# A change to a kernel

A Trainium2 kernel in Tile. Each change is traced through the code before it is run; then its result is given, and at the end why.

## The inputs

From the reference program:

~~~python
D_MODEL = 1024
BATCH = 1
SEQ = 1024
DEPTH = 1
DEC_BATCH = 8
DEC_SEQ = 8
PAST_LEN = 2048
PAGE_SIZE = 128
N_HEADS = 8
QK_NOPE = 64
QK_ROPE = 32
V_DIM = 64
Q_LORA = 256
KV_LORA = 256
MLA_WIDTH = N_HEADS * V_DIM
ATTN_SCALE = 1.0 / math.sqrt(QK_NOPE + QK_ROPE)
ROPE_BASE = 10000.0
Q_BLOCK = 128
LRU_WIDTH = 512
LRU_BLOCKS = 8
LRU_BLOCK = LRU_WIDTH // LRU_BLOCKS
CONV_W = 4
LRU_C = 8.0
EPS = 1e-6
IN_WIDTHS = (Q_LORA, KV_LORA, QK_ROPE, MLA_WIDTH, LRU_WIDTH, LRU_WIDTH, D_MODEL, D_MODEL)
IN_COLS = sum(IN_WIDTHS)
kernel_name = 'hybrid_mla_rglru_decode_step'
~~~

The reference program's inputs, by name, type and shape:

~~~text
x_prompt: float32 [1, 1024, 1024]
x_sample: float32 [8, 8, 1024]
c_prompt: float32 [1, 1024]
c_sample: float32 [8, 1024]
cache_ckv: float32 [1, 160, 128, 256]
cache_kpe: float32 [1, 160, 128, 32]
state_conv: float32 [1, 8, 3, 512]
state_lru: float32 [1, 8, 512]
page_table: int32 [8, 16]
ada_w: float32 [1, 1024, 3072]
ada_b: float32 [1, 3072]
norm_w: float32 [1, 1024]
w_in: float32 [1, 1024, 4128]
q_norm_w: float32 [1, 256]
kv_norm_w: float32 [1, 256]
w_uq: float32 [1, 256, 8, 96]
w_uk: float32 [1, 256, 8, 64]
w_uv: float32 [1, 256, 8, 64]
conv_w: float32 [1, 4, 512]
conv_b: float32 [1, 512]
lru_wa: float32 [1, 8, 64, 64]
lru_ba: float32 [1, 512]
lru_wx: float32 [1, 8, 64, 64]
lru_bx: float32 [1, 512]
lru_lambda: float32 [1, 512]
w_oa: float32 [1, 512, 1024]
w_ob: float32 [1, 512, 1024]
w_out: float32 [1, 1024, 1024]
final_norm_w: float32 [1024]
~~~

## The kernel

This version passes the check below. Parts that the changes do not touch are left out, as marked.

~~~python
import math
from contextlib import ExitStack
import concourse.bass as bass
import concourse.tile as tile
from concourse import bass_utils, mybir
from concourse._compat import with_exitstack
from concourse.masks import make_identity
F32 = mybir.dt.float32
F32R = mybir.dt.float32r
BF16 = mybir.dt.bfloat16
I32 = mybir.dt.int32
AF = mybir.ActivationFunctionType
OP = mybir.AluOpType
AX = mybir.AxisListType
PSUM = bass.MemoryType.PSUM
P = 128
D = 1024
NP = 1024
NB, NT = 8, 8
NS = NB * NT
N = NP + NS
KC = D // P
H = 8
PAGES = 16
EPS = 1e-6
SCALE = 1.0 / math.sqrt(96.0)
NEG = -1e30
GRP = [(0, 364), (364, 362), (726, 362)]
NU = 3 + NP + NB * 11
NC = NU - 3
CGRP = [(0, 372), (372, 370), (742, 370)]
V_BSH, V_BSC, V_NW, V_QW, V_CW, V_CB, V_BA, V_BX, V_LAM, V_H0, V_ST = 0, 8, 16, 24, 26, 42, 46, 50, 54, 58, 90
V_ALL = V_ST + 4 * 24
C_SEL, C_SELP, C_SELS, C_SELF, C_SUB, C_ALL = 0, 16, 144, 272, 400, 401
@with_exitstack
def trunk_step(ctx: ExitStack, tc: tile.TileContext, a, o):
    nc = tc.nc
    V, S, G, T = nc.vector, nc.scalar, nc.gpsimd, nc.tensor
    def f(ap):
        return ap.bitcast(F32)
    def split(hi, lo, src):
        S.copy(hi, src)
        V.tensor_tensor(lo, src, f(hi), OP.subtract)
    def mm3(out, lhs, rhs, start, stop):
        T.matmul(out, lhs[0], rhs[0], start=start, stop=False)
        T.matmul(out, lhs[0], rhs[1], start=False, stop=False)
        T.matmul(out, lhs[1], rhs[0], start=False, stop=stop)
    def pool(stack, name, bufs=1, **kw):
        return stack.enter_context(tc.tile_pool(name=name, bufs=bufs, reuse_waits="tile", **kw))
    const = pool(ctx, "const")
    state = pool(ctx, "state", 4)
    dram = ctx.enter_context(tc.tile_pool(name="dram", bufs=1, space=bass.MemoryType.DRAM))
    g_dram = dram.tile([20, P, N], F32, name="g_dram")
    vec = const.tile([P, V_ALL], F32, name="vec")
    cst = const.tile([P, C_ALL], F32, name="cst")
    sgs = const.tile([P, D], F32, name="sgs")
# ... lines 57 to 60 left out
    ident = const.tile([P, P], F32, name="ident")
    make_identity(nc, ident)
    ident_b = const.tile([P, P], BF16, name="ident_b")
    V.tensor_copy(ident_b, ident)
    ident_r = const.tile([P, P], F32R, name="ident_r")
    V.tensor_copy(ident_r, ident)
    ones = const.tile([P, P], F32, name="ones")
    V.memset(ones, 1.0)
    mneg = const.tile([P, P], BF16, name="mneg")
    V.memset(mneg, 0.0)
    G.affine_select(mneg, mneg, pattern=[[-1, P]], compare_op=OP.is_ge, fill=NEG, base=0, channel_multiplier=1)
    nhalf = const.tile([P, 1], F32, name="nhalf")
    V.memset(nhalf, -0.5)
    epst = const.tile([P, 1], F32, name="epst")
    V.memset(epst, EPS)
    rk = const.tile([P, 9, 64], F32, name="rk")
    kvw = const.tile([P, 256], F32, name="kvw")
    kpn = const.tile([P, 8, 64], F32, name="kpn")
    ats = const.tile([P, 4, NS], F32, name="ats")
    def rms_pow(out, ss, width, tmp):
        n = out.shape[0]
        G.tensor_scalar(tmp, ss, 1.0 / width, EPS, OP.mult, OP.add)
        G.tensor_tensor(out, tmp, nhalf[:n], OP.pow)
    L = [state.tile([P, NU], F32, name=f"L{c}", tag="L") for c in range(4)]
    with ExitStack() as px_:
        hp = pool(px_, "hp", side="right")
        wp = pool(px_, "wp", 2, side="right")
        hh = [hp.tile([P, N], F32R, name=f"hh{k}") for k in range(KC)]
        hl = [hp.tile([P, N], F32R, name=f"hl{k}") for k in range(KC)]
        def weights(src):
            whi = wp.tile([P, KC, P], F32R, name="whi")
            wlo = wp.tile([P, KC, P], F32R, name="wlo")
            for j in range(2):
                raw = wp.tile([P, KC // 2, P], F32, name="wraw", bufs=3)
                nc.sync.dma_start(raw, src[:, 4 * j:4 * j + 4])
                split(whi[:, 4 * j:4 * j + 4], wlo[:, 4 * j:4 * j + 4], raw)
            return whi, wlo
        def u_evac(c, ps, g):
            s, n = GRP[g]
            m = min(n, NP - s)
            S.copy(L[c][:, 3 + s:3 + s + m], ps[:, :m])
            if m < n:
                S.copy(L[c][:, 3 + NP:].rearrange("p (b t) -> p b t", b=NB)[:, :, 3:],
                       ps[:, m:n].rearrange("p (b t) -> p b t", b=NB))
        with ExitStack() as pb:
# ... lines 106 to 108 left out
            sc = p1.tile([P, KC, 32], F32, name="sc", bufs=1)
            S.activation(sc, cT, AF.Sigmoid)
            V.tensor_tensor(sc, sc, cT, OP.mult)
            bsc1 = p1.tile([P, 8], F32, name="bsc1", bufs=1)
            V.tensor_scalar(bsc1, vec[:, V_BSC:V_BSC + 8], 1.0, None, OP.add)
            aff = p1.tile([P, KC, 2, 16], F32, name="aff", bufs=1)
            def ada(src):
                aw = p1.tile([P, KC, 256], F32, name="aw")
                nc.sync.dma_start(aw, src)
                ps = px.tile([P, 256], F32, name="pada", tag="px")
                for j in range(KC):
                    t = j % 4
                    T.matmul(ps[32 * t:32 * t + 32, :], sc[:, j, :], aw[:, j, :], start=j < 4, stop=j >= 4)
                return ps
            xs = []
            for i in range(9):
                n = P if i < 8 else NS
                x = p1.tile([P, D], F32, name=f"x{i}", bufs=1)
                nc.scalar.dma_start(x[:n], a["xp"][i * P:(i + 1) * P] if i < 8 else a["xs"])
                sq = p1.tile([P, D], F32, name="sq", bufs=1)
                st = p1.tile([P, 4], F32, name="st", bufs=4)
# ... lines 130 to 134 left out
            pu = [[pj.tile([P, 512], F32, name=f"pu{c}{g}", tag="pj") for g in range(3)] for c in range(2)]
            for k in range(KC):
# ... lines 137 to 139 left out
                sa = p1.tile([P, 256], F32, name="sa")
                S.copy(sa, pa_)
                pt_ = px.tile([P, 2, 16], F32, name="padt", tag="px")
# ... lines 143 to 147 left out
                h = p1.tile([P, N], F32, name="h", bufs=1)
                for j in range(3):
                    n = 512 if j < 2 else NS
                    pt_ = px.tile([P, 512], F32, name="pxt", tag="px")
                    for i in range(4 if j < 2 else 1):
                        m = P if j < 2 else NS
                        T.transpose(pt_[:, i * P:i * P + m], xs[4 * j + i][:m, k * P:(k + 1) * P], ident[:m, :m])
                    hs = h[:, j * 512:j * 512 + n]
                    if j == 0:
                        V.tensor_scalar(hs, pt_, aff[:, k, 1, 0:1], aff[:, k, 0, 0:1], OP.mult, OP.add)
                    elif j == 1:
                        S.activation(hs, pt_, AF.Identity, bias=aff[:, k, 0, 0:1], scale=aff[:, k, 1, 0:1])
                    else:
                        h3 = hs.rearrange("p (b t) -> p b t", b=NB)
                        V.tensor_tensor(h3, pt_[:, :n].rearrange("p (b t) -> p b t", b=NB),
# ... lines 163 to 179 left out
        def bank(name, dtype=F32, shape=(P, 512)):
            return pc.tile(list(shape), dtype, name=name, tag="pc")
        def project(ct, groups=GRP):
            w = weights(a["w_in"][ct])
            for g, (s, n) in enumerate(groups):
                ps = pj.tile([P, 512], F32, name="pj", tag="pj")
                for k in range(KC):
                    mm3(ps[:, :n], [x[:, k, :] for x in w], [hh[k][:, s:s + n], hl[k][:, s:s + n]],
                        k == 0, k == KC - 1)
                yield g, s, n, ps
        with ExitStack() as pd:
            cc = pool(pd, "cc")
            smask = cc.tile([P, NB, 64], BF16, name="smask")
            nc.gpsimd.dma_start(smask, a["smask"])
            isel = cc.tile([P, P], BF16, name="isel")
# ... lines 195 to 198 left out
            pt = cc.tile([P, NB], I32, name="pt")
            nc.sync.dma_start(pt, a["pt"])
            idx = cc.tile([P, 5, NB], I32, name="idx")
# ... lines 202 to 204 left out
            cnew = cc.tile([NS, 512], F32R, name="cnew")
            knew = cc.tile([NS, 64], F32R, name="knew")
            ctn = cc.tile([P, 2, 2, NS], F32R, name="ctn")
            ktn = cc.tile([P, NS], F32R, name="ktn")
            V.memset(f(ktn[64:128]), 0.0)
            qa = cc.tile([P, 2, H, NS], F32, name="qa")
            qr = cc.tile([P, H, NS], F32, name="qr")
            ol = cc.tile([P, 2, H, NS], F32, name="ol")
            def kv_finish(i, m, ps, tmp_pool):
                tk = slice(i * P, i * P + m)
                sq = tmp_pool.tile([P, 256], F32, name="kvsq")
                st = tmp_pool.tile([P, 4], F32, name="kst", bufs=2)
                S.activation(sq[:m], ps[:m, :256], AF.Square, accum_out=st[:m, 0:1])
                rms_pow(st[:m, 2:3], st[:m, 0:1], 256, st[:m, 1:2])
                ck = tmp_pool.tile([P, 256], F32, name="ck", bufs=3)
                kn = kpn[:, i, :] if i < 8 else tmp_pool.tile([P, 64], F32, name="kn")
                V.scalar_tensor_tensor(ck[:m], ps[:m, :256], st[:m, 2:3], kvw[:m], OP.mult, OP.mult)
                kp = tmp_pool.tile([P, 64], F32, name="kp", bufs=2)
# ... lines 223 to 231 left out
            with ExitStack() as pq:
# ... lines 233 to 235 left out
                for k in range(KC):
                    raw = kq.tile([P, 576], F32, name="kqr", bufs=2)
                    nc.sync.dma_start(raw, a["w_kvq"][k])
                    w = [kq.tile([P, 576], F32R, name=f"kq{x}{k}") for x in "hl"]
# ... lines 240 to 256 left out
                sq = kq.tile([P, 256], F32, name="kvsq")
                st = kq.tile([P, 4], F32, name="kst", bufs=2)
# ... lines 259 to 262 left out
                qln = [kq.tile([P, 2, NS], F32R, name=f"qln{x}") for x in "hl"]
# ... lines 264 to 268 left out
                qta = kq.tile([NS, H, P], F32, name="qta")
                qtb = kq.tile([NS, H, P], F32, name="qtb")
                cos, sin = [rk[:NS, 8, 32 * j:32 * j + 32].rearrange("p r -> p () r").to_broadcast((NS, 4, 32))
                            for j in range(2)]
                for q in range(2):
                    hs = slice(4 * q, 4 * q + 4)
                    wq = [kq.tile([P, 4, 2, P], F32R, name=f"wq{x}") for x in "hl"]
                    for h in range(4):
                        raw = kq.tile([P, 2, P], F32, name="kqr", bufs=2)
# ... lines 278 to 282 left out
                    t1 = kq.tile([NS, 2, 4, 32], F32, name="qt1")
# ... lines 284 to 290 left out
                qn = [kq.tile([P, H, NS], F32R, name=f"qn{x}") for x in "hl"]
# ... lines 292 to 299 left out
                for j in range(2):
                    wk = [kq.tile([P, H, P], F32R, name=f"wk{x}", tag=f"wq{x}") for x in "hl"]
                    for q in range(2):
                        raw = kq.tile([P, 4, P], F32, name="kqr", bufs=2)
# ... lines 304 to 309 left out
            with ExitStack() as pq:
                p2 = pool(pq, "p2")
                lam = vec[:, V_LAM:V_LAM + 4]
                sp = p2.tile([P, 8], F32, name="sp")
                sw = p2.tile([P, 6, 4], F32, name="sw")
# ... lines 315 to 329 left out
                for c in range(4):
                    U = L[c]
# ... lines 332 to 335 left out
                    cv = p2.tile([P, 9, 3], F32, name="cv", bufs=2)
# ... lines 337 to 340 left out
                    uc = p2.tile([P, NU], F32, name="uc", bufs=2)
# ... lines 342 to 345 left out
                    for q in range(2):
                        raw = p2.tile([P, P], F32, name="gwr", bufs=2)
                        nc.sync.dma_start(raw, a["gate_w"][q, c])
                        w = [p2.tile([P, P], F32R, name=f"gw{x}", bufs=4) for x in "hl"]
                        split(w[0], w[1], raw)
                        gw.append(w)
                    r = p2.tile([P, NU], F32, name="r", bufs=2)
                    gi = p2.tile([P, NU], F32, name="gi", bufs=2)
                    for s, n in CGRP:
                        uh = p2.tile([P, 372], F32R, name="uh", bufs=2)
                        ul = p2.tile([P, 372], F32R, name="ul", bufs=2)
# ... lines 357 to 372 left out
                    lo_ = p2.tile([P, 9], F32, name="lo", bufs=2)
# ... lines 374 to 376 left out
                    for g, s, n, ps in project(4 + c):
                        sg = p2.tile([P, 364], F32, name="sg", bufs=4)
# ... lines 379 to 386 left out
            with ExitStack() as pq:
                p4 = pool(pq, "p4")
                qp = [p4.tile([P, 2, 2, H, NT], F32R, name=f"qp{i}") for i in range(2)]
# ... lines 390 to 394 left out
                KEY = (0, 2, 1, 3)
                flat = lambda x: x.rearrange("p i h t -> p (i h t)")
                for b in range(NB):
                    bt = lambda x: x.rearrange("p h (b t) -> p b h t", b=NB)[:, b]
                    qab = p4.tile([P, 2, 2, H, NT], F32R, name="qab", bufs=2)
# ... lines 400 to 405 left out
                    kr = p4.tile([P, 16, 32], F32, name="kr", bufs=2)
                    nc.gpsimd.indirect_dma_start(kr.rearrange("p k r -> p (k r)"), None, kpe_rows,
                                                 bass.IndirectOffsetOnAxis(ap=idx[:, 4, b:b + 1], axis=0))
                    st = p4.tile([64, 32], F32, name="sst", bufs=2)
                    os_ = []
                    for j in range(5):
                        if j < 4:
                            n, nt = 512, 4
                            raw = p4.tile([P, 4, 256], F32, name="raw", bufs=2)
                            nc.gpsimd.indirect_dma_start(raw.rearrange("p k r -> p (k r)"), None, ckv_rows,
                                                         bass.IndirectOffsetOnAxis(ap=idx[:, j, b:b + 1], axis=0))
                            nat = p4.tile([P, 2, 4, 256], F32R, name="nat", bufs=2)
                            G.tensor_scalar(nat[:, 0], raw, 1.0, 0.0, OP.mult, OP.add)
                            V.tensor_tensor(nat[:, 1], raw, f(nat[:, 0]), OP.subtract)
                            kn = p4.tile([P, 4, 2, 32], F32R, name="skn", bufs=2)
                            split(kn[:, :, 0, :], kn[:, :, 1, :], kr[:, 4 * j:4 * j + 4])
                            tt = [[None, None], [None, None]]
                            for i in range(2):
                                for r in range(2):
# ... lines 425 to 427 left out
                                    t_ = p4.tile([P, 512], F32R, name="tt", bufs=6)
                                    (S.copy if i == 0 else V.tensor_copy)(t_, f(pt_).rearrange("p a b -> p (a b)"))
                                    tt[r][i] = t_
                            pt_ = bank("ptk", F32R, (P, 2, P))
# ... lines 432 to 434 left out
                            kt_ = p4.tile([P, 256], F32R, name="skt", bufs=2)
                            S.copy(kt_, f(pt_).rearrange("p a b -> p (a b)"))
                            rot = [(0, 0, 256), (1, 256, 512)]
                        else:
                            n, nt = 64, 1
                            tt = [[ctn[:, i, r, :] for i in range(2)] for r in range(2)]
# ... lines 441 to 450 left out
                        tmp = p4.tile([64, 512], F32, name="stmp")
                        S.copy(tmp[:, :n], ps[64:128, :n])
                        pr = p4.tile([64, 512], F32, name="spr", bufs=2)
# ... lines 454 to 456 left out
                        S.activation(pr[:, :n], pr[:, :n], AF.Exp, bias=st[:, 16 + j:17 + j], scale=SCALE,
                                     accum_out=st[:, 8 + j:9 + j])
                        m = P if j < 4 else NS
                        pt_ = bank("ptp", F32, (P, 4, 64))
                        for k in range(nt):
                            T.transpose(pt_[:m, k, :], pr[:, k * P:k * P + m], ident[:64, :64])
                        pT = p4.tile([P, 4, P], F32R, name="spt", bufs=2)
                        split(pT[:m, :nt, :64], pT[:m, :nt, 64:], pt_[:m, :nt])
                        po = bank("spo")
                        for k in range(nt):
                            for i in range(2):
                                mv = nat[:, i, KEY[k], :] if j < 4 else cnew[:, 256 * i:256 * i + 256]
                                T.matmul(po[:, :256], pT[:m, k, :], mv, start=k + i == 0, stop=k + i == nt)
                        t1 = p4.tile([64, 256], F32, name="so1")
                        S.copy(t1, po[64:128, :256])
                        oj = p4.tile([64, 256], F32, name="soj", bufs=6)
# ... lines 473 to 481 left out
                    acc = p4.tile([64, 256], F32, name="sacc")
                    V.tensor_scalar(acc, os_[0], st[:, 24:25], None, OP.mult)
                    for j in range(1, 5):
                        V.scalar_tensor_tensor(acc, os_[j], st[:, 24 + j:25 + j], acc, OP.mult, OP.add)
                    pt_ = bank("pto", F32, (P, 2, 64))
                    for j in range(2):
                        T.transpose(pt_[:, j, :], acc[:, j * P:j * P + P], ident[:64, :64])
                    for j in range(2):
                        V.tensor_copy(bt(ol[:, j]), pt_[:, j, :].rearrange("p (h t) -> p h t", h=H))
                for c in range(20):
                    for g, s, n, ps in project(10 + c):
                        ev = p4.tile([P, 364], F32, name="ev", bufs=3)
                        (S.copy if g == 1 else V.tensor_copy)(ev[:, :n], ps[:, :n])
                        nc.sync.dma_start(g_dram[c, :, s:s + n], ev[:, :n])
            with ExitStack() as pq:
                p5 = pool(pq, "p5")
                ols = [p5.tile([P, 2, H, NS], F32R, name=f"ols{x}") for x in "hl"]
                split(ols[0], ols[1], ol)
                for q in range(2):
                    raw = p5.tile([P, 2, 256], F32, name="swvr")
                    nc.sync.dma_start(raw, a["w_uv"][q])
                    wv = [p5.tile([P, 2, 256], F32R, name=f"swv{x}") for x in "hl"]
                    split(wv[0], wv[1], raw)
                    for e in range(2):
                        pr = 2 * q + e
                        ps = bank("puv", F32, (P, 2, NS))
                        for j in range(2):
                            mm3(ps.rearrange("p a b -> p (a b)"), [x[:, j, P * e:P * e + P] for x in wv],
                                [x[:, j, 2 * pr:2 * pr + 2, :].rearrange("p a b -> p (a b)") for x in ols],
                                j == 0, j == 1)
                        S.copy(ats[0:64, pr], ps[0:64, 0, :])
                        S.copy(ats[64:128, pr], ps[64:128, 1, :])
        slab_ctx = ExitStack()
        slab = pool(slab_ctx, "slab")
        ct = [[slab.tile([P, NP], F32R, name=f"ct{x}{j}") for x in "hl"] for j in range(2)]
        ql = [[slab.tile([P, NP], F32R, name=f"ql{x}{j}") for x in "hl"] for j in range(2)]
        csr = slab.tile([P, NP], F32, name="csr")
        with ExitStack() as pq:
            p6 = pool(pq, "p6")
            wkv = []
            for k in range(KC):
                raw = p6.tile([P, 320], F32, name="kvr", bufs=3)
                nc.sync.dma_start(raw, a["w_kvq"][k, :, 256:])
                w = [p6.tile([P, 320], F32R, name=f"kv{x}{k}") for x in "hl"]
                split(w[0], w[1], raw)
                wkv.append(w)
            for i in range(8):
                tk = slice(i * P, i * P + P)
                ps = bank("pkv")
                for k in range(KC):
                    mm3(ps[:, :320], (hh[k][:, tk], hl[k][:, tk]), wkv[k], k == 0, k == KC - 1)
                ck, kn, pt_ = kv_finish(i, P, ps, p6)
                for j in range(2):
                    split(ct[j][0][:, tk], ct[j][1][:, tk], pt_[:, j, :])
            HALF = [(0, 512), (512, 512)]
            sqs = {}
            for j in range(2):
                for g, s, n, ps in project(8 + j, HALF):
                    qw = vec[:, V_QW + j:V_QW + j + 1]
                    S.activation(ql[j][0][:, s:s + n], ps[:, :n], AF.Copy, scale=qw)
                    V.scalar_tensor_tensor(ql[j][1][:, s:s + n], ps[:, :n], qw, f(ql[j][0][:, s:s + n]),
                                           OP.mult, OP.subtract)
                    sq = p6.tile([P, 512], F32, name="qsq", bufs=4)
                    S.activation(sq, ps, AF.Square)
                    sqs[j, g] = sq
            for g, (s, n) in enumerate(HALF):
                ps = bank("qss")
                for j in range(2):
                    T.matmul(ps, ones, sqs[j, g], start=j == 0, stop=j == 1)
                rq = p6.tile([P, 512], F32, name="rq")
                S.activation(rq, ps, AF.Sqrt, bias=epst, scale=1.0 / 256)
                V.reciprocal(rq, rq)
                rt = p6.tile([P, 512], F32, name="rt")
                nc.sync.dma_start(rt, a["ropeq"][:, s:s + n])
                V.tensor_tensor(csr[:, s:s + n], rt, rq, OP.mult)
    attn_pool = pool(ctx, "attn", 4, side="right")
    at = [attn_pool.tile([P, N], F32, name=f"at{j}", tag="at") for j in range(4)]
    for j in range(4):
        G.tensor_copy(at[j][:, NP:], ats[:, j])
    with ExitStack() as pc:
        p3 = pool(pc, "p3")
        ps_s = pc.enter_context(tc.tile_pool(name="ps_s", bufs=2, space=PSUM))
        ps_t = pc.enter_context(tc.tile_pool(name="ps_t", bufs=2, space=PSUM))
        ps_j = pc.enter_context(tc.tile_pool(name="ps_j", bufs=2, space=PSUM))
        keys = [p3.tile([P, 2, NP], F32R, name=f"keys{i}") for i in range(3)]
        kT = [ps_s.tile([P, 2, 512], F32, name="kT", tag="sc")]
        for i in range(8):
            T.transpose(kT[0][:64, i // 4, (i % 4) * P:(i % 4 + 1) * P], kpn[:, i, :], ident)
        for i in range(3):
            split(keys[i][64:128, 0, :], keys[i][64:128, 1, :], kT[0][:64].rearrange("p a b -> p (a b)"))
        diag = [p3.tile([P, 2, 256], F32R, name=f"diag{i}") for i in range(2)]
        for d_ in diag:
            V.memset(f(d_[:, :, 0:P]), 0.0)
        def load_split(src, shape, name, bufs):
            n = math.prod(shape)
            raw = p3.tile([P, 512], F32, name=name + "r", tag="wr", bufs=1)
            nc.sync.dma_start(raw[:, :n], src)
            hi = p3.tile([P] + shape, F32R, name=name + "h", bufs=bufs)
            lo = p3.tile([P] + shape, F32R, name=name + "l", bufs=bufs)
            split(hi.rearrange("p a b -> p (a b)"), lo.rearrange("p a b -> p (a b)"), raw[:, :n])
            return hi, lo
        vals, wv = {}, {}
        def make_value(q, i):
            if q not in wv:
                wv[q] = load_split(a["w_uv"][q], [2, 256], "wv", 1)
            w = wv[q]
            tk = slice(i * P, (i + 1) * P)
            ps = ps_j.tile([P, 512], F32, name="pv", tag="pj")
            for j in range(2):
                mm3(ps[:, :256], (ct[j][0][:, tk], ct[j][1][:, tk]), [x[:, j, :] for x in w], j == 0, j == 1)
            v = p3.tile([P, 2, 2, P], F32R, name="v", bufs=10)
            pr = ps[:, :256].rearrange("p (a b d) -> p a b d", a=2, b=2)
            for e in range(2):
                split(v[:, :, e, 64 * e:64 * e + 64], v[:, :, e, 64 - 64 * e:128 - 64 * e], pr[:, :, e, :])
            vals[q, i] = v
        def make_keys(pr):
            w = load_split(a["w_uk"][pr], [2, P], "wk", 1)
            for g in range(2):
                tk = slice(g * 512, g * 512 + 512)
                ps = ps_j.tile([P, 512], F32, name="pk", tag="pj")
                for j in range(2):
                    mm3(ps, [x[:, j, :] for x in w], (ct[j][0][:, tk], ct[j][1][:, tk]), j == 0, j == 1)
                for e in range(2):
                    kt = keys[(2 * pr + e) % 3]
                    split(kt[0:64, 0, tk], kt[0:64, 1, tk], ps[64 * e:64 * e + 64, :])
                yield
        qs = {}
        def make_query(h):
            w = load_split(a["w_uq"][h], [2, P], "wq", 2)
            q = p3.tile([P, 2, NP], F32R, name="q", bufs=2)
            qs[h] = q
            for g, (s, n) in enumerate(HALF):
                ps = ps_j.tile([P, 512], F32, name="pq", tag="pj")
                for j in range(2):
                    mm3(ps[:, :n], [x[:, j, :] for x in w], [x[:, s:s + n] for x in ql[j]], j == 0, j == 1)
                t = p3.tile([P, 512], F32, name="qt", bufs=2)
                V.tensor_tensor(t, ps, csr[:, s:s + n], OP.mult)
                S.copy(q[:, 0, s:s + n], t)
                G.tensor_tensor(q[:, 1, s:s + n], t, f(q[:, 0, s:s + n]), OP.subtract)
                yield
        probs = {}
        def scores(h, qb):
            w = (qb + 1) * P
            nch = 1 if w <= 512 else 2
            cw = max(w // nch, 256)
            used = min(cw, w)
            qt = slice(qb * P, qb * P + P)
            q, kt = qs[h], keys[h % 3]
            ps = ps_s.tile([P, 2, 512], F32, name="sc", tag="sc")
            for c in range(nch):
                ks = slice(c * cw, c * cw + cw)
                last = c == nch - 1
                mm3(ps[:, c, :cw], (q[:, 0, qt], q[:, 1, qt]), (kt[:, 0, ks], kt[:, 1, ks]), True, not last)
                if last:
                    T.matmul(ps[:, c, used - P:used], ident_b, mneg, start=False, stop=True)
            mx = p3.tile([P, 4], F32, name="mx", bufs=6)
            V.tensor_reduce(mx[:, 0:1], ps[:, :nch, :used], AX.XY, OP.max)
            V.tensor_scalar(mx[:, 1:2], mx[:, 0:1], -SCALE, None, OP.mult)
            pr = p3.tile([P, NP], F32, name="pr", bufs=4)
            S.activation(pr[:, :w].rearrange("p (a b) -> p a b", a=nch), ps[:, :nch, :used], AF.Exp,
                         bias=mx[:, 1:2], scale=SCALE, accum_out=mx[:, 2:3])
            V.reciprocal(mx[:, 3:4], mx[:, 2:3])
            G.tensor_scalar(pr[:, :w], pr[:, :w], mx[:, 3:4], 0.0, OP.mult, OP.add)
            probs[h, qb] = pr
        turned = {}
        def turn(h, g, j):
            pT = [p3.tile([P, 2, 256], F32R, name=f"pt{x}", bufs=6) for x in "hl"]
            pr = [probs[h, 2 * g + i] for i in range(2)]
            ps = ps_t.tile([P, 2, 2, P], F32, name="ptr", tag="tr")
            for k in range(2):
                for i in range(2):
                    if not (j == g and k == 1 and i == 0):
                        kc = 2 * j + k
                        T.transpose(ps[:, k, i, :], pr[i][:, kc * P:(kc + 1) * P], ident)
            if j < g:
                split(pT[0], pT[1], ps.rearrange("p k i q -> p k (i q)"))
            else:
                dg = diag[(4 * h + g) % 2]
                split(pT[0][:, 0], pT[1][:, 0], ps[:, 0].rearrange("p i q -> p (i q)"))
                split(dg[:, 0, P:], dg[:, 1, P:], ps[:, 1, 1, :])
            turned[h, g, j] = pT
        def weigh(h, g):
            e = h % 2
            po = ps_j.tile([P, 512], F32, name="po", tag="pj")
            dg = diag[(4 * h + g) % 2]
            for k in range(2 * g + 2):
                st = vals[h // 4, k][:, (h % 4) // 2, e, :]
                mv = (dg[:, 0, :], dg[:, 1, :]) if k == 2 * g + 1 else [x[:, k % 2, :] for x in turned[h, g, k // 2]]
                T.matmul(po[:, :256], st, mv[0], start=k == 0, stop=False)
                T.matmul(po[:, :256], st, mv[1], start=False, stop=k == 2 * g + 1)
                if k % 2 and k < 2 * g + 1:
                    yield
            hr, lr = (slice(0, 64), slice(64, 128)) if e == 0 else (slice(64, 128), slice(0, 64))
            tmp = p3.tile([P, 256], F32, name="at_", bufs=2)
            S.copy(tmp[hr], po[lr, :256])
            V.tensor_tensor(at[h // 2][hr, g * 256:g * 256 + 256], po[hr, :256], tmp[hr], OP.add)
            yield
        def values(q, ks):
            for k in ks:
                make_value(q, k)
                yield
        def side(h, g):
            r = []
            if h + 1 < H and g == 0:
                side.q = make_query(h + 1)
                if h % 2:
                    side.k = make_keys((h + 1) // 2)
            if h + 1 < H and g < 2:
                r.append(side.q)
                if h % 2:
                    r.append(side.k)
            if h == 0 and g < 3:
                r += [values(0, [2 * g + 2]), values(0, [2 * g + 3])]
            if h == 3 and g == 3:
                r += [values(1, [0]), values(1, [1])]
            if h == 4 and g < 3:
                r += [values(1, [2 * g + 2]), values(1, [2 * g + 3])]
            return r
        with tc.manual_schedule(engines={mybir.EngineType.PE}):
            for _ in make_keys(0):
                pass
            for _ in make_query(0):
                pass
            for _ in values(0, range(2)):
                pass
            units = [(h, g) for h in range(H) for g in range(4)]
            scores(0, 0)
            scores(0, 1)
            for n, (h, g) in enumerate(units):
                fill = []
                sd = side(h, g)
                prev = weigh(*units[n - 1]) if n else iter(())
                nxt = units[n + 1] if n + 1 < len(units) else None
                if nxt:
                    scores(nxt[0], 2 * nxt[1])
                turn(h, g, 0)
                if nxt:
                    scores(nxt[0], 2 * nxt[1] + 1)
                npv = units[n - 1][1] + 1 if n else 0
                items = [prev] * npv + sd
                slots = g + 1
                done = 0
                for j in range(1, g + 2):
                    upto = len(items) * j // slots
                    for it in items[done:upto]:
                        next(it, None)
                    done = upto
                    if j <= g:
                        turn(h, g, j)
            for _ in weigh(*units[-1]):
                pass
    slab_ctx.close()
    pm = pool(ctx, "pm", side="right")
    merged = [[pm.tile([P, N], F32R, name=f"mg{x}{c}") for x in "hl"] for c in range(KC)]
    with ExitStack() as pe:
        py = pool(pe, "py")
        ps_y = pool(pe, "ps_y", 8, space=PSUM)
        lru = [[py.tile([P, N], F32R, name=f"lru{x}{j}") for x in "hl"] for j in range(4)]
        att = [[py.tile([P, N], F32R, name=f"att{x}{j}") for x in "hl"] for j in range(4)]
        for j in range(4):
            split(lru[j][0], lru[j][1], L[j][:, :N])
        def branch(src, c, xs, g_at):
            raw = py.tile([P, 4, P], F32, name="yraw", bufs=2)
            nc.sync.dma_start(raw, src[c])
            w = state.tile([P, 2, 4, P], F32R, name="yw", tag="L")
            split(w[:, 0], w[:, 1], raw)
            sg = attn_pool.tile([P, N], F32, name="sg", tag="at")
            nc.sync.dma_start(sg, g_dram[g_at + c])
            S.activation(sg, sg, AF.Sigmoid)
            for g, (s, n) in enumerate(GRP):
                ps = ps_y.tile([P, 512], F32, name="py", tag="py")
                for k in range(4):
                    mm3(ps[:, :n], (w[:, 0, k, :], w[:, 1, k, :]), [x[:, s:s + n] for x in xs[k]], k == 0, k == 3)
                yield s, n, ps, sg
        def gate_a():
            for j in range(4):
                for s, n in GRP:
                    ga = py.tile([P, 364], F32, name="ga", bufs=2)
                    nc.sync.dma_start(ga[:, :n], g_dram[j, :, s:s + n])
                    gs = py.tile([P, 364], F32, name="gs", bufs=2)
                    S.activation(gs[:, :n], ga[:, :n], AF.Sigmoid)
                    V.tensor_tensor(ga[:, :n], ga[:, :n], gs[:, :n], OP.mult)
                    V.tensor_tensor(at[j][:, s:s + n], at[j][:, s:s + n], ga[:, :n], OP.mult)
                split(att[j][0], att[j][1], at[j])
        gate_a()
        for c in range(KC):
            t = {}
            for s, n, ps, sg in branch(a["w_ob"], c, lru, 12):
                t[s] = py.tile([P, 364], F32, name="yt", bufs=4)
                V.tensor_tensor(t[s][:, :n], ps[:, :n], sg[:, s:s + n], OP.mult)
            for s, n, ps, sg in branch(a["w_oa"], c, att, 4):
                V.tensor_tensor(sg[:, s:s + n], ps[:, :n], sg[:, s:s + n], OP.mult)
                V.tensor_tensor(t[s][:, :n], t[s][:, :n], sg[:, s:s + n], OP.add)
                split(merged[c][0][:, s:s + n], merged[c][1][:, s:s + n], t[s][:, :n])
    with ExitStack() as pe:
        po_ = pool(pe, "po")
        ps_o = pool(pe, "ps_out", 6, space=PSUM)
        ps_g = pool(pe, "ps_g", 2, space=PSUM)
        wo = []
        for k in range(KC):
            w = [po_.tile([P, D], F32R, name=f"wo{x}{k}") for x in "hl"]
            for j in range(2):
                raw = po_.tile([P, 512], F32, name="oraw", bufs=2)
                nc.sync.dma_start(raw, a["w_out"][k * P:(k + 1) * P, 512 * j:512 * j + 512])
                split(w[0][:, 512 * j:512 * j + 512], w[1][:, 512 * j:512 * j + 512], raw)
            wo.append(w)
        rows = []
        for i, c0 in enumerate((C_SELP, C_SELS, C_SELF)):
            t = po_.tile([P, D], F32, name=f"row{i}")
            for j in range(2):
                ps = ps_g.tile([P, 512], F32, name="pgb", tag="pg")
                T.matmul(ps, cst[:, c0:c0 + P], sgs[:, 512 * j:512 * j + 512], start=True, stop=True)
                V.tensor_copy(t[:, 512 * j:512 * j + 512], ps)
            rows.append(t)
        for i in range(9):
            m = P if i < 8 else NS
            tk = slice(i * P, i * P + m)
            x = po_.tile([P, D], F32, name="xo", bufs=2)
            nc.scalar.dma_start(x[:m], a["xp"][tk] if i < 8 else a["xs"])
            for j in range(2):
                js = slice(512 * j, 512 * j + 512)
                ps = ps_o.tile([P, 512], F32, name="pout", tag="po")
                for k in range(KC):
                    mm3(ps[:m], [y[:, tk] for y in merged[k]], [y[:, js] for y in wo[k]], k == 0, k == KC - 1)
                t = state.tile([P, 512], F32, name="ot", tag="L")
                V.tensor_tensor(t[:m], ps[:m], rows[0 if i < 8 else 1][:m, js], OP.mult)
                V.tensor_tensor(x[:m, js], x[:m, js], t[:m], OP.add)
            t = state.tile([P, D], F32, name="osq", tag="L")
            st = const.tile([P, 4], F32, name="ost", bufs=2)
            S.activation(t[:m], x[:m], AF.Square, accum_out=st[:m, 0:1])
            rms_pow(st[:m, 2:3], st[:m, 0:1], D, st[:m, 1:2])
            V.scalar_tensor_tensor(x[:m], x[:m], st[:m, 2:3], rows[2][:m], OP.mult, OP.mult)
            nc.sync.dma_start(o["y"][tk], x[:m])
_OUTS = {"y": (N, D), "ckv": (N, 256), "kpe": (N, 32), "conv": (P, 4, 9, 3), "lru": (P, 4, 9)}
def _layout(i):
    import numpy as np
    c = np.ascontiguousarray
    i = {k: np.asarray(v) for k, v in i.items()}
    r = {"xp": c(i["x_prompt"][0]), "xs": c(i["x_sample"].reshape(NS, D)),
         "cache_ckv": c(i["cache_ckv"][0]), "cache_kpe": c(i["cache_kpe"][0])}
    cT = np.zeros((P, KC, 32), np.float32)
    cT[:, :, 0:1] = i["c_prompt"].reshape(1, KC, P).transpose(2, 1, 0)
    cT[:, :, 1:9] = i["c_sample"].reshape(NB, KC, P).transpose(2, 1, 0)
    r["cT"] = cT
    r["pt"] = c(np.repeat(i["page_table"].T, 8, axis=0))
    per = lambda v: v.reshape(-1, P).T
    vec = np.zeros((P, V_ALL), np.float32)
    ada_b = i["ada_b"][0]
    vec[:, V_BSH:V_BSH + 8], vec[:, V_BSC:V_BSC + 8] = per(ada_b[:D]), per(ada_b[D:2 * D])
    vec[:, V_NW:V_NW + 8], vec[:, V_QW:V_QW + 2] = per(i["norm_w"][0]), per(i["q_norm_w"][0])
    vec[:, V_CW:V_CW + 16] = i["conv_w"][0].reshape(4, 4, P).transpose(2, 1, 0).reshape(P, 16)
    for at, name in ((V_CB, "conv_b"), (V_BA, "lru_ba"), (V_BX, "lru_bx"), (V_LAM, "lru_lambda")):
        vec[:, at:at + 4] = per(i[name][0])
    vec[:, V_H0:V_H0 + 32] = i["state_lru"][0].reshape(NB, 4, P).transpose(2, 1, 0).reshape(P, 32)
    vec[:, V_ST:] = i["state_conv"][0].reshape(NB, 3, 4, P).transpose(3, 2, 0, 1).reshape(P, 96)
    r["vec"] = vec
    ada = i["ada_w"][0].reshape(KC, P, 3, KC, P)
    r["ada_ss"] = c(ada[:, :, :2].transpose(3, 1, 0, 2, 4).reshape(KC, P, KC, 256))
    r["ada_g"] = c(ada[:, :, 2].reshape(KC, P, 4, 256).transpose(2, 1, 0, 3))
    r["rows"] = c(np.stack([ada_b[2 * D:], i["final_norm_w"]]))
    r["kvw"] = c(i["kv_norm_w"])
    w_in = i["w_in"][0]
    order = np.r_[1056:1568, 1568:2080, 0:256, 544:1056, 2080:3104, 3104:4128]
    r["w_in"] = c(w_in[:, order].reshape(KC, P, 30, P).transpose(2, 1, 0, 3))
    swap = np.r_[16:32, 0:16]
    r["w_kvq"] = c(np.concatenate([w_in[:, :544], w_in[:, 512 + swap]], 1).reshape(KC, P, 576))
    uq = i["w_uq"][0]
    uq = np.concatenate([uq, uq[:, :, 64 + swap]], 2).reshape(2, P, H, P)
    r["w_uq"] = c(uq.transpose(2, 1, 0, 3))
    r["w_uk"] = c(i["w_uk"][0].reshape(2, P, 4, P).transpose(2, 1, 0, 3))
    r["w_uv"] = c(i["w_uv"][0].reshape(2, P, 2, 256).transpose(2, 1, 0, 3))
    ukT = np.zeros((2, P, H, P), np.float32)
    ukT[:, :64] = i["w_uk"][0].reshape(2, P, H, 64).transpose(0, 3, 2, 1)
    r["w_ukT"] = ukT
    gate = np.zeros((2, 4, P, P), np.float32)
    for q, name in enumerate(("lru_wa", "lru_wx")):
        for n in range(8):
            e = 64 * (n % 2)
            gate[q, n // 2, e:e + 64, e:e + 64] = i[name][0, n]
    r["gate_w"] = gate
    r["w_oa"] = c(i["w_oa"][0].reshape(4, P, KC, P).transpose(2, 1, 0, 3))
    r["w_ob"] = c(i["w_ob"][0].reshape(4, P, KC, P).transpose(2, 1, 0, 3))
    r["w_out"] = c(i["w_out"][0])
    half = 16
    inv = np.power(10000.0, -np.arange(half) / half).astype(np.float32)
    pos = np.r_[np.arange(NP), 2048 + np.tile(np.arange(NT), NB)].astype(np.float32)
    ang = pos[:, None] * inv[None, :]
    cos, sin = np.cos(ang), np.sin(ang)
    cos, sin = np.concatenate([cos, cos], 1), np.concatenate([-sin, sin], 1)
    rk = np.zeros((9 * P, 64), np.float32)
    rk[:N, :32], rk[:N, 32:] = cos, sin
    r["ropek"] = c(rk.reshape(9, P, 64).transpose(1, 0, 2))
    r["ropeq"] = c(np.concatenate([np.ones((64, NP), np.float32), cos[:NP].T, sin[:NP].T], 0))
    cst = np.zeros((P, C_ALL), np.float32)
    for t in range(4):
        for j in range(9):
            cst[32 * t + j, C_SEL + j] = 1.0
            if j:
                cst[32 * t + j, C_SELS + NT * (j - 1):C_SELS + NT * j] = 1.0
        cst[32 * t, C_SELP:C_SELP + P] = 1.0
    cst[9, C_SELP:C_SELP + P] = cst[9, C_SELS:C_SELS + P] = cst[10, C_SELF:C_SELF + P] = 1.0
    cst[:, C_SUB] = np.arange(P) % 8
    r["cst"] = cst
    mask = np.full((P, NB, NB, NT), 0.0, np.float32)
    mask[:64] = NEG
    for row in range(64):
        for b in range(NB):
            mask[row, b, b, :row % 8 + 1] = 0.0
    r["smask"] = mask.reshape(P, NB, NS)
    return r
def kernel(**inputs):
    import numpy as np
    import concourse.bacc as bacc
    arrays = _layout(inputs)
    nc = bacc.Bacc("TRN2", target_bir_lowering=False, num_devices=1)
    a = {k: nc.dram_tensor(k, v.shape, mybir.dt.from_np(v.dtype), kind="ExternalInput").ap() for k, v in arrays.items()}
    o = {k: nc.dram_tensor("out_" + k, v, F32, kind="ExternalOutput").ap() for k, v in _OUTS.items()}
    with tile.TileContext(nc) as tc:
        trunk_step(tc, a, o)
    r = bass_utils.run_bass_kernel_spmd(nc, [arrays], core_ids=[0]).results[0]
    y, ckv, kpe = (r["out_" + k] for k in ("y", "ckv", "kpe"))
    conv = r["out_conv"].transpose(2, 3, 1, 0).reshape(9, 3, 512)
    lru = r["out_lru"].transpose(2, 1, 0).reshape(9, 512)
    c = np.ascontiguousarray
    return (c(y[:NP].reshape(1, NP, D)), c(y[NP:].reshape(NB, NT, D)),
            c(ckv[:NP].reshape(1, 1, NP, 256)), c(kpe[:NP].reshape(1, 1, NP, 32)),
            c(conv[:1][None]), c(lru[:1][None]),
            c(ckv[NP:].reshape(1, NB, NT, 256)), c(kpe[NP:].reshape(1, NB, NT, 32)),
            c(conv[1:][None]), c(lru[1:][None]))
~~~

## The check

Each version is built for the chip and then run in the instruction-level simulator with its race detector on. The run must end, and the outputs must be finite and agree with the reference within bounds. A version can fail by a data race, a semaphore race, a deadlock, NaN or inf, wrong values, a read of memory that it has not written, or a refusal by the build. The simulator fills memory that was never written with NaN and refuses most reads of bytes that still belong to an earlier tile. Tile gives a tile its slot at its first write; tiles of one tag take their slots in the order in which the code first writes them, while other ready work may be reordered; a deadlock over slots is found when the kernel is built.

## Change 1, to the kernel above

~~~diff
--- before.py
+++ after.py
@@ -682,34 +682,35 @@
                 yield
         def side(h, g):
             r = []
-            if h + 1 < H and g == 0:
+            if h + 1 < H and g == 2:
                 side.q = make_query(h + 1)
                 if h % 2:
                     side.k = make_keys((h + 1) // 2)
-            if h + 1 < H and g < 2:
+            if h + 1 < H and g in (1, 2):
                 r.append(side.q)
                 if h % 2:
                     r.append(side.k)
-            if h == 0 and g < 3:
-                r += [values(0, [2 * g + 2]), values(0, [2 * g + 3])]
-            if h == 3 and g == 3:
-                r += [values(1, [0]), values(1, [1])]
-            if h == 4 and g < 3:
-                r += [values(1, [2 * g + 2]), values(1, [2 * g + 3])]
+            if h == 0 and g == 3:
+                r += [values(0, [k]) for k in range(7, -1, -1)]
+            if h == 3 and g < 2:
+                r += [values(1, [k]) for k in ((7, 6, 5, 4) if g else (3, 2))]
+            if h == 4 and g == 3:
+                r += [values(1, [k]) for k in (1, 0)]
             return r
         with tc.manual_schedule(engines={mybir.EngineType.PE}):
             for _ in make_keys(0):
                 pass
             for _ in make_query(0):
                 pass
-            for _ in values(0, range(2)):
-                pass
-            units = [(h, g) for h in range(H) for g in range(4)]
-            scores(0, 0)
-            scores(0, 1)
+            units = [(h, g) for h in range(H) for g in range(3, -1, -1)]
+            scores(0, 6)
+            scores(0, 7)
             for n, (h, g) in enumerate(units):
-                fill = []
                 sd = side(h, g)
+                if n == 0:
+                    for it in sd[:6]:
+                        next(it)
+                    sd = sd[6:]
                 prev = weigh(*units[n - 1]) if n else iter(())
                 nxt = units[n + 1] if n + 1 < len(units) else None
                 if nxt:
~~~

### Trace

1. Hunks in order. `side`: head h+1's query and key generators are created at g == 2 and stepped at g == 2 and 1 (tags `q`, `wqh/l`, `wkh/l`, `wr`, `pj`; tiles `keys[0..2]`). Values: all of q=0 at (0,3), k from 7 down; q=1 at (3,1), (3,0) and (4,3) (tag `v`, 10 slots). Prologue: two values removed, `units` runs g = 3,2,1,0, and first scores are blocks 6 and 7. Loop: at n == 0 six side items run before anything else; `fill` is dropped. Indirectly touched: `pth/ptl` (6 slots), `pr` (4), `diag`, `sc`.

2. First trip, n=0, (0,3). `sd` holds eight generators. `for it in sd[:6]: next(it)` makes values 7,6,5,4,3,2, leaving 1 and 0. `prev` is empty and npv = 0. `scores(0,4)`, `turn(0,3,0)` and `scores(0,5)` follow. There are 2 items over 4 slots: upto = 0,1,1,2. Value 1 comes before `turn(0,3,2)`, value 0 last, after `turn(0,3,3)`. All eight `vals[0,k]` exist before `weigh(0,3)`, first stepped at n=1. The two removed prologue values are thus replaced.

3. Does the first `scores(0,6)` have its operands? `make_keys(0)` and `make_query(0)` are exhausted first, so both 512-column groups are written. For qb=6: w=896, nch=2, cw=used=448; the mask goes to columns 320..447 of chunk 1, inside what `mm3` opened there. For qb=7: cw=512, exactly one 2 KiB bank. The Trainium skill's PSUM page limits a matmul output to one bank; `ps` is [P,2,512], so each chunk has its own. The reduce and Exp read `:used`, all written.

4. Next head's query. At (h,2) `side.q = make_query(h + 1)`, and its first `next` makes columns 0..511; at (h,1) the second makes 512..1023. First consumer is `scores(h+1,6)`, issued in (h,0), where `nxt` = (h+1,3). It reads columns 768..895, one unit after they are written. `q` has two slots: q[h+1] takes q[h-1]'s. That tile's last reader is `scores(h-1,1)`, issued in unit (h-1,1). Earlier on PE, so no cycle.

5. Keys are three fixed tiles, so an early overwrite would give wrong values rather than a slot wait. h=1: `make_keys(1)` writes heads 2 and 3, tiles 2 and 0, while head 1 still scores from tile 1; head 0's scores ended in (0,1). h=3: heads 4,5 go to tiles 1,2, head 3 uses tile 0. h=5: heads 6,7 go to tiles 0,1, head 5 uses tile 2. Both groups finish in (h,1), ahead of `scores(h+1,6)` in (h,0). For even h, `side.k` is never appended. Head 3's keys, made at h=1, survive until h=3's `scores(3,1)`: the next writes at (3,2) touch only tiles 1 and 2. Closed for every head.

6. Is any generator used before creation? g=2 precedes g=1 in `units`, and for h=7 the test `h + 1 < H` skips both blocks.

7. Value slots. Sixteen tiles pass through ten slots. q=0 fills eight. At (3,1), (1,7) and (1,6) take the free two; (1,5) and (1,4) need those of (0,7) and (0,6). Only g=3 weighs read these, and `weigh(3,3)` is completed in unit (3,2). At (3,0), (1,3) and (1,2) need (0,5) and (0,4), last read by `weigh(3,2)`, completed in (3,1). At (4,3), (1,1) and (1,0) need (0,3) and (0,2), last read by `weigh(3,1)`, completed in (3,0). (0,1) and (0,0), still wanted by `weigh(3,0)` inside (4,3), are never displaced. Each required release stands earlier in PE order than the producing matmuls.

8. Are q=1 values complete on use? `weigh(4,3)` is the first with `h // 4` = 1 and is stepped in (4,2). By the end of (4,3) all eight exist: 7,6,5,4 then 3,2 then 1,0. `wv` has one slot; `wv[0]`'s last matmul is in (0,3), and `wv[1]` loads at (3,1), so the refill waits only on old work.

9. Turned-probability slots: can a seventh tile block PE? In (h,2), four tiles of (h,3) are live. `turn(h,2,0)` is the fifth. Items number 4 (h=7), 5 or 6, so j=1 steps at least one `prev`: `weigh` k=0,1 consumes tile (h,3,0). `turn(h,2,1)` is the sixth; `turn(h,2,2)` the seventh, which takes the consumed tile's slot. The freeing matmuls precede its transposes on PE. In (h,1) at most 3+2 are live; in (h,3), 1+4.

10. Are all weighs finished inside their unit? `weigh` for g=3 yields at k=1,3,5 and once at the end: four steps, and npv = 4. g=0 yields once and npv = 1. The last slot has upto = len(items), so nothing is left over. The final `weigh(7,0)` is drained after the loop.

11. `diag[(4 * h + g) % 2]`: units alternate 1,0,1,0 and the next head starts at 1 after 0. The turn of unit n writes the tile that `weigh(n-1)` does not read; the tile's previous reader, `weigh(n-2)`, ended in unit n-1. Zeroed columns 0:P are not rewritten, since turns write only `P:`.

12. `pr`: two tiles current, two for the next unit, four slots. The next unit's `scores` reuses tiles whose last transposes were the previous unit's `turn(·,g,g)`. Block 2g has 2g+1 column blocks, and `turn` skips the transpose for i=0, k=1, j=g, so no unwritten column is read. `split` at j==g reads only `ps[:,0]` and `ps[:,1,1]`, and `weigh` reads index 0 for k=2g.

13. `pj`, two slots: items list every `prev` before `sd`, so an open `po` never overlaps another side tile's start; at most its slot and that of an already evacuated tile are held. (3,1) is the fullest: 9 items over 2 slots, upto 4 then 9; the three weigh steps end before the key and value tiles begin. In n=0 the six values cycle two slots through their splits, which depend only on their own matmuls and free `v` slots. The skill's TensorE page states that matmuls complete in program order, and Tile adds the cross-engine waits.

14. `at`: each (h,g) writes its own half and 256 columns once, so order is irrelevant; the merge stage starts after all of them. No shape, dtype, engine or pool size changed, so operand legality and space are unaffected. The omitted part of `kv_finish` is not involved in the order.

15. Weighing: the riskiest new access is reuse of `v` slots with no spare, (1,5) and (1,4) over the slots of (0,7) and (0,6) and onward; it closes because `weigh(3,3)` finishes in unit (3,2), ahead of `(7, 6, 5, 4) if g else (3, 2)` at (3,1). Keys and turned tiles close likewise. The forecast is a pass.

Verdict before the run: it passes the check (chance of passing: 92 in 100).

### Result

The version passed the check.

## Why change 1 passed

A near version read memory that it had not written, or went out of bounds:

~~~text
RuntimeError: Attempt to read data for sbuf tensor q_7881 (id: 1069) accessed memory that's potentially conflicting with
  - ev_6798 (line 493, id: 911)
~~~

From that version to this one:

~~~diff
--- before.py
+++ after.py
@@ -683,9 +683,9 @@
         def side(h, g):
             r = []
-            if h + 1 < H and g == 1:
+            if h + 1 < H and g == 2:
                 side.q = make_query(h + 1)
                 if h % 2:
                     side.k = make_keys((h + 1) // 2)
-            if h + 1 < H and g < 2:
+            if h + 1 < H and g in (1, 2):
                 r.append(side.q)
                 if h % 2:
~~~

The easiest place to break is the second half of the next head's query. In unit (h,0), `scores(nxt[0], 2 * nxt[1])` is `scores(h+1, 6)`, which reads `q` columns 768..895. It is issued before any item of `items` in that unit. `make_query` writes columns 0..511 on its first `next` and 512..1023 on its second. With `g == 2` and `g in (1, 2)` the two steps fall in (h,2) and (h,1), both before (h,0).

The near version had `g == 1` and `g < 2`, so the second step fell in (h,0), after that unit's first `scores`. At that point `scores(h+1, 6)` named bytes of the new `q` tile that no instruction had yet written. The message fits: a read of `q_7881` met bytes of `ev_6798`, the earlier `ev` tile from the projection stage. Likely `q_7881` is head 1's query, since the message gives no head.

The deciding rule comes from the message and the code: a tile's bytes must be written, in traced order, before a plain matmul, such as those of `scores`, reads them. For odd h the same two lines also move the second group of `make_keys`, which the near version's first `scores` would have preceded too (not run separately).

On a chip. No chip run of this version is shown, and a pass in the simulator leaves that open.

The trace in hindsight. The forecast was right. Step 4 decided it: it puts the second `next` at (h,1) and the first reader in (h,0), exactly the gap that the near version lacked. Step 5 does the same for `keys`. Recounting the value slots, the `(3,1)` item split of 4 then 9, the turned tiles and the weigh steps gives the trace's numbers. Step 15 ranks the `v` slots as riskiest, while the near run points to the query's timing, which step 4 had closed. The pass settles the slot doubts of steps 7, 9 and 13 for the build and simulator. No step rests on left-out lines.

To carry over. When the order of units is reversed, list for each generator the unit of its last step and the first reader's columns; the largest blocks now come first, so the second half of the query and both halves of the keys must be written before that unit's leading `scores`.
